# A change to a kernel

A Trainium2 kernel in Tile. Each change is traced through the code before it is run; then its result is given, and at the end why.

## The inputs

From the reference program:

~~~python
D_MODEL = 1024
BATCH = 1
SEQ = 512
DEPTH = 2
N_BRANCH = 4
BRANCH_WIDTH = 256
HEAD_DIM = 64
N_HEADS = BRANCH_WIDTH // HEAD_DIM
MLA_Q_RANK = 256
MLA_KV_RANK = 128
MLA_NOPE_DIM = 64
MLA_ROPE_DIM = 32
MLA_V_DIM = BRANCH_WIDTH // N_HEADS
ROPE_BASE = 10000.0
CONV_CH = BRANCH_WIDTH
CONV_WIDTH = 31
FORGET_BIAS_INIT = 3.0
Q_BLOCK = 128
N_GROUPS = 4
EXPERTS_PER_GROUP = 8
N_EXPERTS = N_GROUPS * EXPERTS_PER_GROUP
TOP_K = 2
EXPERT_FF = 256
ROW_BLOCK = 128
NORM_EPS = 1e-5
IN_SPLITS = (MLA_Q_RANK, MLA_KV_RANK, MLA_ROPE_DIM, 3 * BRANCH_WIDTH, 2 * CONV_CH, 3 * BRANCH_WIDTH, N_HEADS, N_BRANCH * D_MODEL)
N_IN = sum(IN_SPLITS)
kernel_name = 'hybrid_mla_stickbreak_conformer_fox_hiermoe'
~~~

The reference program's inputs, by name, type and shape:

~~~text
x: float32 [1, 512, 1024]
positions: int32 [1, 512]
w_in: float32 [2, 1024, 6564]
b_gate: float32 [2, 4096]
b_forget: float32 [2, 4]
mla_q_norm: float32 [2, 256]
mla_kv_norm: float32 [2, 128]
mla_w_uq: float32 [2, 256, 384]
mla_w_ukv: float32 [2, 128, 512]
conv_w: float32 [2, 31, 256]
conv_b: float32 [2, 256]
conv_ln_g: float32 [2, 256]
conv_ln_b: float32 [2, 256]
w_branch: float32 [2, 4, 256, 1024]
w_o: float32 [2, 1024, 1024]
ln1_g: float32 [2, 1024]
ln1_b: float32 [2, 1024]
w_router_group: float32 [2, 1024, 4]
b_router_group: float32 [2, 4]
w_router_expert: float32 [2, 1024, 32]
b_router_expert: float32 [2, 32]
w_exp_gate: float32 [2, 32, 1024, 256]
w_exp_up: float32 [2, 32, 1024, 256]
w_exp_down: float32 [2, 32, 256, 1024]
ln2_g: float32 [2, 1024]
ln2_b: float32 [2, 1024]
~~~

## The kernel

This version passes the check below. Parts that the changes do not touch are left out, as marked.

~~~python
from contextlib import ExitStack
import ml_dtypes
import numpy as np
import concourse.bass as bass
import concourse.tile as tile
from concourse import mybir
from concourse._compat import with_exitstack
F32 = mybir.dt.float32
F32R = mybir.dt.float32r
BF = mybir.dt.bfloat16
I32 = mybir.dt.int32
U32 = mybir.dt.uint32
AF = mybir.ActivationFunctionType
OP = mybir.AluOpType
AX = mybir.AxisListType
ENG = mybir.EngineType
PSUM = bass.MemoryType.PSUM
DRAM = bass.MemoryType.DRAM
L = 2
S = 512
D = 1024
KD = D // 128
ALPHA = float((2.0 * L) ** 0.25)
EPS = 1e-5
NEG = -1e30
# ... lines 26 to 34 stand in the diff
GC = 1280
TWO_PI_HI = 6.28125
TWO_PI_MID = float(np.float32(2 * np.pi - 6.28125) // np.float32(2.0 ** -20) * 2.0 ** -20)
TWO_PI_LO = float(2 * np.pi - 6.28125 - TWO_PI_MID)
MAGIC = float(1.5 * 2 ** 23)
TO_128 = float(1.5 * 2 ** 30)
class Op:
    def __init__(self, f=None, h=None, l=None):
        self.f, self.h, self.l = f, h, l
    def __getitem__(self, ix):
        g = lambda a: None if a is None else a[ix]
        return Op(g(self.f), g(self.h), g(self.l))
def consts_array():
# ... lines 48 to 59 left out
    c[:, C_MISC + 1] = np.where(i % 32 < 16, -1.0, 1.0)
    c[:, C_MISC + 2] = EPS
    c[:, C_MISC + 3] = np.pi / 2
    c[:, C_MISC + 16:C_MISC + 48] = np.arange(32)
    c[:, C_MISC + 48:C_MISC + 56] = np.arange(8)
    c[:, C_MISC + 4:C_MISC + 12] = 128.0 * np.arange(8)
# ... lines 66 to 71 stand in the diff
    c = [np.eye(128), NEG * (i[None, :] > i[:, None]), NEG * (i[:, None] >= i[None, :]), i[:, None] < i[None, :],
         np.broadcast_to(i, (128, 128))]
    return np.stack(c, axis=1).astype(ml_dtypes.bfloat16)
@with_exitstack
def mixer_moe_kernel(ctx: ExitStack, tc: tile.TileContext, a, out, dbg=None):
    nc = tc.nc
    PE, ACT, DVE, POOL, SP = nc.tensor, nc.scalar, nc.vector, nc.gpsimd, nc.sync
    consts = ctx.enter_context(tc.tile_pool(name="consts", bufs=1))
    small = ctx.enter_context(tc.tile_pool(name="small", bufs=2))
# ... lines 81 to 93 stand in the diff
        inst = ACT.activation(out_, in_, func, **kw)
        if func not in (AF.Copy, AF.Identity, AF.Abs, AF.Square):
            if table["pre"] is not None:
                tc.add_manual_dep(inst.ins, table["pre"].ins.name, order, reason="activation table")
            table["users"].append(inst)
    def use_table(name):
        pre = ACT.preload_act_table_set(name)
        for u in table["users"]:
            tc.add_manual_dep(pre.ins, u.ins.name, order, reason="activation table")
        table["pre"], table["users"] = pre, []
    def pool(name, side="left"):
        p = tc.tile_pool(name=name, bufs=1, side=side, reuse_waits="tile")
        return p, p.__enter__()
    def close(p):
        p.__exit__(None, None, None)
    def mm(o, x, y, start, stop):
        if x.h is not None and y.h is not None:
            PE.matmul(o, x.h, y.h, start=start, stop=False)
            PE.matmul(o, x.h, y.l, start=False, stop=False)
            PE.matmul(o, x.l, y.h, start=False, stop=stop)
        else:
            PE.matmul(o, x.f, y.f, start=start, stop=stop)
# ... lines 116 to 118 left out
    def split(h, l, src, scale=1.0):
        act(h, src, AF.Copy, scale=scale)
        if scale == 1.0:
            DVE.tensor_tensor(l, src, h, op=OP.subtract)
        else:
            DVE.scalar_tensor_tensor(l, src, scale, h, op0=OP.mult, op1=OP.subtract)
    def pbank(tag, bufs):
        return ps.tile([128, 512], F32, name="ps_" + tag, tag=tag, bufs=bufs)
    def ps_mm():
        return pbank("mm", 3)
    def ps_s():
        return pbank("s", 2)
    def ps_t():
        return pbank("t", 1)
    def ps_p():
# ... lines 134 to 151 stand in the diff
            self.fill()
            r = self.have.pop(0)
            self.fill()
            return r
    def split_chunk(pl, src, width, bufs):
        n = src.shape[-1]
# ... lines 158 to 177 left out
    def x_tiles():
        wpool, wts = pool("wts")
        raws = Stream(wts, "raw", MR, 2 * GC)
        xpool, xp = pool("xpool")
        return wpool, wts, raws, xpool, xp.tile([128, KD, S], F32R, name="xh"), xp.tile([128, KD, S], F32R, name="xl")
    def mixer_weights(l):
# ... lines 184 to 190 left out
        last = gates(2)
        srcs += last[:3] + wo[:1] + last[3:] + wo[1:]
        return srcs
    cst = consts.tile([128, NC_COLS], F32, name="cst")
    wpool, wts, raws, xpool, xh, xl = x_tiles()
    for src in mixer_weights(0):
        raws.add(src)
    raws.limit = 1
# ... lines 199 to 201 left out
    for q in range(4):
        raw = sp.tile([128, 1024], F32, name="xraw", bufs=4)
# ... lines 204 to 208 left out
    raws.limit = 1 << 30
    ident = cst[:, C_ID:C_ID + 128]
    neg_suf = cst[:, C_SUF:C_SUF + 128]
# ... lines 212 to 214 left out
    bfc = consts.tile([128, 5, 128], BF, name="bfc")
    SP.dma_start(bfc, a["consts_bf"])
    id_b, caus_b, diag_b, pre_b = (bfc[:, j] for j in range(4))
    suf_r = consts.tile([128, 128], F32R, name="suf_r")
    act(suf_r, neg_suf, AF.Copy)
    ones_b = consts.tile([128, 128], BF, name="ones_b")
# ... lines 221 to 229 stand in the diff
        X = Op(h=xh, l=xl)
        mpool, mp = pool("macc", "right")
        sbw = mp.tile([128, KD, S], F32R, name="sbw", tag="macc")
        ypool, yp = pool("ypool", "right")
        att, ap = pool("att", "right")
        def tmp(name="u", n=S):
# ... lines 236 to 242 left out
        def zgroup(evac, c=256, widths=(128, 128)):
# ... lines 244 to 246 left out
            def col(i):
                def f():
                    p = ps_mm()
                    c0 = sum(widths[:i])
                    group(p[:widths[i]], [(w[0](k, c0, c0 + widths[i]), X[:, k]) for k in range(KD)])
                    evac(i, p)
# ... lines 253 to 259 left out
                def f():
                    p = ps_mm()
                    group(p[:, :256], [(X[:, k, t * 128:(t + 1) * 128], w[0](k, 0, 256)) for k in range(KD)])
                    v_put(v, t, p)
# ... lines 264 to 312 left out
            def __init__(self, v):
                self.v, self.items = v, [(h, kt) for h in range(4) for kt in (3, 2, 1, 0)]
                self.pz, self.e, self.hl, self.at, self.acc, self.py = {}, {}, {}, {}, {}, {}
# ... lines 316 to 350 left out
            def weights(self, i):
                n = S - self.items[i][1] * 128
                self.at[i] = tmp("at")[:, :n]
                act(self.at[i], self.pz.pop(i), AF.Exp)
# ... lines 355 to 457 left out
            def f(c, p):
                for hh in range(2):
                    o, i = dst[2 * c + hh][:64], p[hh * 64:hh * 64 + 64]
                    if eng is ACT:
                        act(o, i, AF.Copy)
                    else:
                        DVE.tensor_copy(o, i)
# ... lines 465 to 488 left out
        halves = slice(0, 64), slice(64, 128)
# ... lines 490 to 544 left out
        raws.queue = SP
# ... lines 546 to 586 left out
            def f():
                if t == 0:
                    mla["wu"] = raws.get()
                p = mla["p"] = ps_mm()
                PE.matmul(p[:, :256], zk[0][0][:, t * 128:(t + 1) * 128], mla["wu"][:, 1280:1536], start=True, stop=True)
                v_put(v, t, p)
            return f
        def mla_k(c):
            def f():
                kh.extend((tmp("kh"), tmp("kh")))
                p = ps_mm()
                PE.matmul(p, mla["wu"][:, 1024 + c * 128:1152 + c * 128], zk[0][0], start=True, stop=True)
                head_evac(DVE, kh)(c, p)
                for h in (2 * c, 2 * c + 1):
                    act(kh[h][64:96], kr, AF.Copy)
# ... lines 602 to 608 left out
            def f():
                mla[j] = tmp("r1")
                DVE.tensor_tensor(mla[j], qmm(2 + j), (cos_t, sin_t)[j], op=OP.mult)
            return f
        def mla_q(c):
            def f():
                qh.extend((tmp("qh"), tmp("qh")))
                head_evac(ACT, qh)(c, qmm(c))
                for h in (2 * c, 2 * c + 1):
                    r = slice(32 * h, 32 * h + 32)
                    DVE.tensor_tensor(qh[h][64:96], mla[0][r], mla[1][r], op=OP.add)
# ... lines 620 to 645 left out
            def __init__(self, evac, c=256, widths=(128, 128)):
                self.evac, self.c, self.widths, self.w = evac, c, widths, []
            def load(self, q):
                def f():
                    if q == 0:
                        self.raw = raws.get()
                    n = self.raw.shape[-1] // 2
                    h, l = split_chunk(wts, self.raw[:, q * n:(q + 1) * n], GC, HLB)
                    self.w.append(Op(h=h.rearrange("p (k c) -> p k c", c=self.c), l=l.rearrange("p (k c) -> p k c", c=self.c)))
                return f
            def unit(self, i, q):
                def f():
                    if q == 0:
                        self.p = ps_mm()
                    c0 = sum(self.widths[:i])
                    for k in range(4):
                        mm(self.p[:self.widths[i]], self.w[q][:, k, c0:c0 + self.widths[i]], X[:, q * 4 + k], q + k == 0, q + k == 4)
# ... lines 663 to 675 left out
        for where, i, f in ((pre, at_k + 2, ksq), (second, at_k + 2, ksum), (mid, at_k + 3, kpow),
                            (pre, at_k + 4, kscale), (mid, at_k + 5, forget_a), (second, at_k + 6, forget_b),
                            (pre, at_k + 7, forget_c), (second, at_k + 7, forget_d), (pre, at_k + 8, forget_e),
                            (pre, at_q + 4, qsq), (second, at_q + 4, qsum), (mid, at_q + 5, qpow),
                            (mid, at_q + 6, qscale)):
            where[i].append(f)
        at = max(at_k + 6, 10)
# ... lines 683 to 685 left out
        at = max(at + 1, at_q + 6)
# ... lines 687 to 721 left out
        po = []
# ... lines 723 to 746 left out
        R = routing(rp)
# ... lines 748 to 761 left out
        ws = rp.tile([128, 2, 36], F32, name="ws")
        st, mv, pw, pc, pl, xt = {}, {}, {}, {}, {}, {}
# ... lines 764 to 767 left out
                st[t] = small.tile([128, 2, 6], F32, name="st", bufs=4)
# ... lines 769 to 800 left out
        def affine(t, eng=POOL, queue=POOL):
# ... lines 802 to 843 left out
        manual = tc.manual_schedule()
# ... lines 845 to 876 left out
        project(3, 4, KD)
        logits(1)
        R.choose(1)
        R.count(0)
        R.count(1)
# ... lines 882 to 903 stand in the diff
        raw_columns(3, 1)
        raw_router(3, 0)
        raw_router(3, 1)
        raw_affine(3)
        logits(2)
        raw_logits(3)
        R.choose(2, 3)
        R.count(2)
        R.count(3)
# ... lines 913 to 919 stand in the diff
        def __init__(self, rp):
            U = lambda name, shape, dt=F32: rp.tile([128] + list(shape), dt, name=name)
            T = lambda name, shape, dt=F32: small.tile([128] + list(shape), dt, name=name, bufs=1)
            self.lg = T("lg", [4, 40])
            DVE.memset(self.lg[:, :, 36:], NEG)
            self.g8, self.e8 = T("g8", [4, 8]), T("e8", [4, 8])
# ... lines 926 to 934 stand in the diff
            for t in ts:
                DVE.max(self.g8[:, t], lg[:, t, 32:])
            for t in ts:
                DVE.max_index(self.gi[:, t], self.g8[:, t], lg[:, t, 32:])
            for t in ts:
# ... lines 940 to 954 left out
        def count(self, t):
            ob = self.ob[:, 0, t]
            if t == 0:
                self.pr = ps_p()
            prv = self.pr[:, :128].rearrange("p (t e) -> p t e", e=NE)
            PE.matmul(prv[:, t], pre_b, ob, start=t == 0, stop=False, skip_group_check=True)
            if t < 3:
                PE.matmul(prv[:, t + 1:], ones_b, bc(ob[:, None], [128, 3 - t, NE]), start=False, stop=False,
                          skip_group_check=True)
            PE.matmul(prv, ones_b, bc(self.ob[:, 1, t, None], [128, 4, NE]), start=False, stop=t == 3,
                      skip_group_check=True)
# ... lines 966 to 969 left out
        def slots(self, rp, scratch):
            T = lambda name, shape, dt=F32: rp.tile([128] + list(shape), dt, name=name)
            num8 = cst[:, C_MISC + 4:C_MISC + 12]
            tokid = cst[:, C_MISC + 56:C_MISC + 64].rearrange("p (w t) -> p w t", t=4)
            io = bfc[:, 4]
            prv = self.pr[:, :128].rearrange("p (t e) -> p t e", e=NE)
            cnb = self.cnb = small.tile([128, 128], F32, name="cnb", bufs=1)
            self.totals()
            ACT.copy(cnb[:32], self.pc[:32])
            pst = ps_t()
            PE.matmul(pst[:, 0:32], cnb[:32], cst[:32, C_PRE:C_PRE + 32], start=True, stop=True)
            PE.matmul(pst[:, 32:64], cnb[:32], ident[:32, :32], start=True, stop=True)
            prod = scratch[:, :8 * NE].rearrange("p (q t e) -> p q t e", t=4, e=NE)
            DVE.tensor_tensor(prod, self.oo, bc(prv[:, None], [128, 2, 4, NE]), op=OP.mult)
            slot = T("slot", [2, 4])
# ... lines 985 to 991 stand in the diff
            DVE.scalar_tensor_tensor(hone.rearrange("p q t h -> p (q t) h"),
                                     bc(hi.rearrange("p q t o -> p (q t) o"), [128, 8, 8]), TO_128,
                                     bc(num8[:, None, :], [128, 8, 8]), op0=OP.subtract, op1=OP.is_equal)
            hval = T("hval", [2, 4, 2, 8], BF)
            for w in range(2):
# ... lines 997 to 999 left out
            for q in range(2):
                for t in range(4):
                    DVE.tensor_scalar(rone[:, q, t], io, low[:, q, t:t + 1], 0.0, op0=OP.add, op1=OP.is_equal)
                    for w in range(2):
                        PE.matmul(pt_[:, :8], rone[:, q, t], hval[:, q, t, w], start=q + t + w == 0,
# ... lines 1005 to 1018 stand in the diff
            ACT.preload_act_table_set("exp_and_others")
            table.update(pre=None, users=[])
            act(self.ge, self.ge, AF.Exp)
# ... lines 1022 to 1114 stand in the diff
            sg = xb.tile([128, 256], F32, name="sg", tag="sg", bufs=2)
            act(sg, p[:, :256], AF.Silu)
            DVE.tensor_tensor(sg, sg, p[:, 256:512], op=OP.mult)
            s_["sg"] = sg
        def hidden_t(key):
            s_ = st[key]
            pt = ps_t()
            for c in range(2):
                PE.transpose(pt[:, c * 128:(c + 1) * 128], s_["sg"][:, c * 128:(c + 1) * 128], ident)
# ... lines 1124 to 1160 stand in the diff
                SP.dma_start(dst, x1_dram[t * 256:(t + 1) * 256].rearrange("(t p) d -> p t d", p=128))
            elif name == "ln":
                ln.append(dst)
                SP.dma_start(dst[:, 0], a["ln2_g"][l:l + 1].to_broadcast([128, D]))
                SP.dma_start(dst[:, 1], a["ln2_b"][l:l + 1].to_broadcast([128, D]))
            else:
# ... lines 1167 to 1191 stand in the diff
                p = (ps_p() if hf else ps_y()) if j % 2 else ps_s()
                for k in range(4):
                    PE.transpose(p[:, k * 128:(k + 1) * 128], gs[j][:, (hf * 4 + k) * 128:(hf * 4 + k + 1) * 128],
                                 ident)
                (ACT.copy if hf or j in ONACT else DVE.tensor_copy)(xs[:, hf * 4:hf * 4 + 4, j * 128:(j + 1) * 128],
# ... lines 1197 to 1264 stand in the diff
        yt, mv, pt = [], [], {}
        scrap = []
        def add(t, q):
            DVE.scalar_tensor_tensor(x2[t], yt[t][:, q], (w1, w2)[q][:, t], x2[t], op0=OP.mult, op1=OP.add)
        def stats(t):
# ... lines 1270 to 1276 left out
            st = small.tile([128, 2, 6], F32, name="st", bufs=4)
# ... lines 1278 to 1303 left out
        def lows(t):
            for hf in range(2):
                o = (slice(None), slice(hf * 4, hf * 4 + 4), slice(t * 128, (t + 1) * 128))
                DVE.tensor_tensor(dst[2][o], pt[t][hf].rearrange("p (k c) -> p k c", c=128), dst[1][o], op=OP.subtract)
        def values(t, j):
            group(ready[j * 2 + t // 2][:, t % 2 * 256:t % 2 * 256 + 256],
                  [(X[:, k, t * 128:(t + 1) * 128], wv[j](k, 0, 256)) for k in range(KD)])
        with tc.manual_schedule():
# ... lines 1312 to 1323 stand in the diff
                for src in mixer_weights(l + 1)[2:]:
                    raws.add(src)
                raws.queue = POOL
                raws.fill()
                wv = [split_group(wts, nxt[n], 256) for n in range(2)]
                X = Op(h=dst[1], l=dst[2])
# ... lines 1330 to 1361 left out
    for l in range(L):
        if l == 0:
            par = par0
        else:
            par = small.tile([128, NP_COLS], F32, name="par")
            SP.dma_start(par, a["params"][l])
        DVE.tensor_scalar(par[:, P_GB:P_GB + 32], par[:, P_GB:P_GB + 32], 0.5, None, op0=OP.mult)
        moved = moe(l, *mixer(l, wpool, wts, raws, xpool, xh, xl, par, ready))
        if l + 1 < L:
            wpool, wts, raws, xpool, xh, xl = x_tiles()
        ready = combine(l, (raws, xh, xl, wts, par), *moved)
        close(moved[-1])
def layout(inp):
    g = {k: np.asarray(v) for k, v in inp.items()}
    c = np.ascontiguousarray
    w = g["w_in"].reshape(L, KD, 128, -1).transpose(0, 2, 1, 3)
    cols = lambda lo, hi: c(w[..., lo:hi]).reshape(L, 128, -1)
    gates = w[..., 2468:].reshape(L, 128, KD, 4, 4, 256).transpose(0, 3, 4, 1, 2, 5)
    wbr = g["w_branch"].reshape(L, 4, 2, 128, 4, 256).transpose(0, 1, 4, 3, 2, 5)
    wg = np.concatenate([gates, wbr], axis=4).reshape(L, 4, 4, 128, 10 * 256)
# ... lines 1382 to 1389 left out
    col = lambda v, n: v.reshape(L, n, 128).transpose(0, 2, 1)
# ... lines 1391 to 1404 left out
    kp = lambda v: v.reshape(L, NE, KD, 128, 256).transpose(0, 1, 3, 2, 4)
# ... lines 1406 to 1439 left out
~~~

## The check

Each version is built for the chip and then run in the instruction-level simulator with its race detector on. The run must end, and the outputs must be finite and agree with the reference within bounds. A version can fail by a data race, a semaphore race, a deadlock, NaN or inf, wrong values, a read of memory that it has not written, or a refusal by the build. The simulator fills memory that was never written with NaN and refuses most reads of bytes that still belong to an earlier tile. Tile gives a tile its slot at its first write; tiles of one tag take their slots in the order in which the code first writes them, while other ready work may be reordered; a deadlock over slots is found when the kernel is built.

## Change 1, to the kernel above

~~~diff
--- before.py
+++ after.py
@@ -26,9 +26,15 @@
 NE = 32
 SLOTS = 1024
 CAP = 128
+HALF = 64
+LEAD, WIDE = 4, 4
+UNITS = (NE - WIDE) // 2 + WIDE
+OVER = 16
+NO_ROW = 2048.0
 BOUND = "offsets follow from counts of the router's choices, which add up to the number of slots"
 C_ID, C_SUF, C_STRICT, C_STEP, C_PRE, C_MISC = 0, 128, 256, 384, 896, 928
-NC_COLS = C_MISC + 64
+C_KEY, C_KEYC, C_WIN, C_UNIT, C_ROW = C_MISC + 64, C_MISC + 96, C_MISC + 97, C_MISC + 101, C_MISC + 138
+NC_COLS = C_ROW + 9
 P_GB, P_CW, P_CB, P_CG, P_CBETA, P_QN, P_KN, P_FB, P_L1G, P_L1B, P_L2G, P_L2B = (
     0, 32, 94, 96, 98, 100, 102, 103, 104, 112, 120, 128)
 NP_COLS = 136
@@ -66,6 +72,14 @@
     c[:, C_MISC + 56:C_MISC + 60] = i[:, None]
     c[:, C_MISC + 60:C_MISC + 64] = 128.0 * np.arange(4)
     c[:, C_MISC + 12:C_MISC + 16] = np.arange(4)
+    e = np.arange(NE)
+    key = np.where(e < LEAD, 2.0 ** 20 * (LEAD - e), 0) + NE - 1 - e
+    c[:, C_KEY:C_KEY + NE] = key
+    c[:NE, C_KEYC] = key
+    c[:, C_WIN:C_WIN + 4] = CAP * np.arange(4)
+    c[:, C_UNIT:C_UNIT + UNITS + OVER] = CAP * np.arange(UNITS + OVER)
+    c[:, C_ROW:C_ROW + 8] = NO_ROW - 128.0 * np.arange(8)
+    c[:, C_ROW + 8] = -i
     return c
 def consts_bf_array():
     i = np.arange(128)
@@ -81,13 +95,14 @@
     ps = ctx.enter_context(tc.tile_pool(name="ps", bufs=2, space=PSUM))
     dram = ctx.enter_context(tc.tile_pool(name="dram", bufs=1, space=DRAM))
     MR, HLB, UB = 2, 4, 28
-    ER, HG = 11, 4
-    ROWS, PRE, N_T0 = 48, 9, 42
-    LOADS = {6: ("x1",), 5: ("x1",), 4: ("nxt",), 3: ("nxt",), 2: ("ln",)}
-    LOADS_END = {6: ("x1",), 5: ("x1",), 4: ("ln",)}
+    ER, ER2 = 11, 4
+    N_T0 = 42
+    LOADS = {4: ("x1",), 3: ("x1", "nxt"), 2: ("nxt", "ln")}
+    LOADS_END = {4: ("x1",), 3: ("x1",), 2: ("ln",)}
     FILL, ROPE_AT = "kqag", 5
     ONACT, DVE_STATS = (), ((0,), (3,))
     HOT = POOL
+    assert UNITS + OVER <= C_ROW - C_UNIT
     order = mybir.DependencyInfo(mybir.DependencyClass.NoSync, mybir.DependencyReason.DATA)
     table = dict(pre=None, users=[])
     def act(out_, in_, func, **kw):
@@ -134,18 +149,38 @@
         return pbank("p", 1)
     def ps_y():
         return pbank("y", 1)
+    class Ring:
+        def __init__(self, first, n):
+            self.parts, self.at = [(first, n)], 0
+        def more(self, pl, n):
+            assert self.at <= self.parts[0][1]
+            self.parts.append((pl, n))
+        def last(self, shape, name):
+            pl, n = self.parts[0]
+            return pl.tile(shape, F32, name=name, tag="er0", bufs=n)
+        def tile(self, shape, name):
+            at = self.at % sum(n for _, n in self.parts)
+            self.at += 1
+            for i, (pl, n) in enumerate(self.parts):
+                if at < n:
+                    return pl.tile(shape, F32, name=name, tag="er%d" % i, bufs=n)
+                at -= n
     class Stream:
         def __init__(self, pl, tag, bufs, width):
             self.pl, self.tag, self.bufs, self.width = pl, tag, bufs, width
             self.todo, self.have, self.issued, self.limit, self.queue = [], [], 0, 1 << 30, SP
         def add(self, src):
             self.todo.append(src)
+        def buffer(self):
+            return self.pl.tile([128, self.width], F32, name=self.tag, tag=self.tag, bufs=self.bufs)
         def fill(self):
             while self.todo and len(self.have) < self.bufs - 1 and self.issued < self.limit:
                 self.issued += 1
                 src = self.todo.pop(0)
+                if callable(src):
+                    src = src()
                 n = src.shape[-1]
-                r = self.pl.tile([128, self.width], F32, name=self.tag, tag=self.tag, bufs=self.bufs)
+                r = self.buffer()
                 self.queue.dma_start(r[:, :n], src)
                 self.have.append(r[:, :n])
         def get(self):
@@ -221,9 +256,11 @@
     DVE.memset(ones_b, 1.0)
     ones_n = consts.tile([128, 128], F32, name="ones_n")
     DVE.memset(ones_n, -1.0)
+    one_c = consts.tile([128, 1], F32, name="one_c")
+    DVE.memset(one_c, 1.0)
     x_dram = dram.tile([S, D], F32, name="x_dram")
     x1_dram = dram.tile([S, D], F32, name="x1_dram")
-    ys_dram = dram.tile([SLOTS + CAP, D], F32, name="ys_dram")
+    ys_dram = dram.tile([SLOTS, D], F32, name="ys_dram")
     cos_t = consts.tile([128, S], F32, name="cos_t")
     sin_t = consts.tile([128, S], F32, name="sin_t")
     def mixer(l, wpool_, wts, raws, xpool, xh, xl, par, ready):
@@ -882,22 +919,24 @@
         for p in (fpool, ypool, mpool):
             close(p)
         epool, ep = pool("est", "right")
-        est = Stream(ep, "er", ER, 2048)
-        for e in range(NE):
-            for c in range(2):
-                est.add(a["w_gu"][l, e, :, c * 2048:(c + 1) * 2048])
-            if e == 1 or e > 2:
-                est.add(a["w_dn"][l, max(e - 2, 0)])
-        for e in range(NE - 2, NE):
-            est.add(a["w_dn"][l, e])
+        R.ep = ep
+        ring = Ring(ep, ER)
+        est = Stream(ep, "er", ER + ER2 - 1, 2048)
+        est.buffer = lambda: ring.tile([128, 2048], "er")
         gs = []
-        est.queue = SP
-        for n in (PRE - 2, PRE):
-            g = ep.tile([128, 2, D], F32, name="g", tag="er", bufs=ER)
+        for n in range(2):
+            g = ring.tile([128, 2, D], "g")
             DVE.memset(g[:, 0, :1], 0.0)
             gs += [g[:, 0], g[:, 1]]
-            est.limit = n
-            est.fill()
+        for e in range(0, LEAD, 2):
+            for c in range(2):
+                for j in range(2):
+                    est.add(a["w_gu"][l, e + j, :, c * 2048:(c + 1) * 2048])
+        for j in range(2):
+            est.add(a["w_dn"][l, j])
+        est.queue = SP
+        est.limit = ER - 2
+        est.fill()
         evac(3, 1, pw.pop(3))
         raw_stats(3)
         router(2)
@@ -913,7 +952,7 @@
         toki = R.slots(rp, lng)
         for p in (rpool, wpool_):
             close(p)
-        return R, toki, manual, epool, ep, est, gs
+        return R, toki, manual, epool, ring, est, gs
     def bc(x, shape):
         return x.to_broadcast(shape)
     class routing:
@@ -926,9 +965,8 @@
             self.gi, self.ei = U("gi", [4, 8], U32), U("ei", [4, 8], U32)
             self.gsel, self.ml = U("gsel", [4, 4]), U("ml", [2, NE])
             self.oo, self.lt, self.ob = U("oo", [2, 4, NE], BF), U("lt", [2, 4, NE], BF), U("ob", [2, 4, NE], BF)
-            self.regs = T("regs", [84], I32)[:1]
+            self.regs = T("regs", [100], I32)[:1]
             DVE.memset(self.regs, 0)
-            self.sloti = small.tile([128, 2, 4], I32, name="sloti")
         def choose(self, *ts):
             num4, num32 = cst[:, C_MISC + 12:C_MISC + 16], cst[:, C_MISC + 16:C_MISC + 48]
             lg = self.lg
@@ -985,7 +1023,6 @@
             DVE.tensor_reduce(slot, prod, axis=AX.X, op=OP.add)
             hi = T("hi", [2, 4, 1])
             DVE.tensor_scalar(hi[:, :, :, 0], slot, 63.5, TO_128, op0=OP.subtract, op1=OP.add)
-            ACT.copy(self.sloti, slot)
             low = T("low", [2, 4])
             DVE.scalar_tensor_tensor(low, hi[:, :, :, 0], TO_128, slot, op0=OP.subtract, op1=OP.subtract)
             hone = T("hone", [2, 4, 8])
@@ -1005,14 +1042,115 @@
                                   stop=q + t + w == 5)
             toki = small.tile([128, 8], I32, name="toki")
             DVE.tensor_copy(toki, pt_[:, :8])
-            self.slot, self.pst = slot, pst
+            self.pst = pst
+            self.prs = self.ep.tile([128, 4, NE], F32, name="prs", bufs=1)
+            ACT.copy(self.prs, prv)
+            self.oos = self.ep.tile([128, 2, 4, NE], BF, name="oos", bufs=1)
+            DVE.tensor_copy(self.oos, self.oo)
             return toki
+        def plan(self):
+            T = lambda name, n: self.kp.tile([128, n], F32, name=name, bufs=1)
+            tb, c = self.tb, self.cnb[:NE, 0:1]
+            off_r, cnt_r = tb[:NE, 0], tb[:NE, 1]
+            io = cst[:NE, C_MISC + 16:C_MISC + 48]
+            col = T("plan", 16)[:NE]
+            rank, full, cap, base, off, exc, nwin, ovw, end, ecol = (col[:, j:j + 1] for j in range(10))
+            vb = col[:, 10:11]
+            rows = col[:, 11:14]
+            m32 = T("m32", NE)[:NE]
+            key = T("key", NE)[:NE]
+            keyc = T("keyc", 1)[:NE]
+            DVE.scalar_tensor_tensor(key, cnt_r, 32.0, cst[:NE, C_KEY:C_KEY + NE], op0=OP.mult, op1=OP.add)
+            DVE.scalar_tensor_tensor(keyc, c, 32.0, cst[:NE, C_KEYC:C_KEYC + 1], op0=OP.mult, op1=OP.add)
+            DVE.tensor_scalar(m32, key, keyc, None, op0=OP.is_gt)
+            DVE.tensor_reduce(rank, m32, axis=AX.X, op=OP.add)
+            perm = T("perm", NE)[:NE]
+            DVE.tensor_scalar(perm, io, rank, None, op0=OP.is_equal)
+            DVE.tensor_tensor(m32, cnt_r, neg_suf[:NE, :NE], op=OP.mult)
+            DVE.tensor_reduce(off, m32, axis=AX.X, op=OP.add)
+            DVE.scalar_tensor_tensor(off, off, -1.0, c, op0=OP.mult, op1=OP.subtract)
+            DVE.tensor_scalar(base, rank, float(LEAD), 0.0, op0=OP.subtract, op1=OP.max)
+            DVE.tensor_scalar(full, base, float(WIDE), float(HALF), op0=OP.min, op1=OP.mult)
+            DVE.scalar_tensor_tensor(base, rank, float(HALF), full, op0=OP.mult, op1=OP.add)
+            DVE.tensor_scalar(cap, rank, float(LEAD), float(HALF), op0=OP.is_ge, op1=OP.mult)
+            DVE.tensor_scalar(full, rank, float(LEAD + WIDE), None, op0=OP.is_lt)
+            DVE.tensor_tensor(cap, cap, full, op=OP.mult)
+            DVE.tensor_scalar(cap, cap, float(HALF), None, op0=OP.add)
+            DVE.tensor_tensor(exc, c, cap, op=OP.subtract)
+            w4 = T("w4", 4)[:NE]
+            DVE.tensor_scalar(w4, cst[:NE, C_WIN:C_WIN + 4], exc, None, op0=OP.is_lt)
+            DVE.tensor_reduce(nwin, w4, axis=AX.X, op=OP.add)
+            DVE.tensor_copy(ecol, cst[:NE, C_MISC + 56:C_MISC + 57])
+            p = ps_t()
+            PE.matmul(p[:NE, 128:129], cst[:NE, C_PRE:C_PRE + NE], nwin, start=True, stop=True)
+            PE.matmul(p[0:1, 0:NE], ecol, perm, start=True, stop=True)
+            PE.matmul(p[0:1, NE:2 * NE], off, perm, start=True, stop=True)
+            DVE.tensor_copy(self.regs[:, 0:2 * NE], p[0:1, 0:2 * NE])
+            DVE.tensor_copy(ovw, p[:NE, 128:129])
+            DVE.tensor_tensor(end, ovw, nwin, op=OP.add)
+            sel, s2 = T("sel", OVER)[:NE], T("sel2", OVER)[:NE]
+            DVE.tensor_scalar(sel, io[:, :OVER], ovw, None, op0=OP.is_ge)
+            DVE.tensor_scalar(s2, io[:, :OVER], end, None, op0=OP.is_lt)
+            DVE.tensor_tensor(sel, sel, s2, op=OP.mult)
+            DVE.tensor_tensor(rows[:, 1:2], off, cap, op=OP.add)
+            DVE.scalar_tensor_tensor(vb, ovw, -float(CAP), rows[:, 1:2], op0=OP.mult, op1=OP.add)
+            DVE.tensor_tensor(rows[:, 0:1], base, off, op=OP.subtract)
+            DVE.tensor_tensor(rows[:, 2:3], cap, base, op=OP.add)
+            DVE.scalar_tensor_tensor(rows[:, 2:3], ovw, float(CAP), rows[:, 2:3], op0=OP.mult, op1=OP.subtract)
+            DVE.tensor_scalar(rows[:, 2:3], rows[:, 2:3], float(UNITS * CAP), None, op0=OP.add)
+            dg = self.kp.tile([128, 3, NE], F32, name="dg", bufs=1)[:NE]
+            for k in range(3):
+                DVE.tensor_scalar(dg[:, k], ident[:NE, :NE], rows[:, k:k + 1], -1.0, op0=OP.mult, op1=OP.mult)
+            p = ps_t()
+            PE.matmul(p[0:1, 0:OVER], ecol, sel, start=True, stop=True)
+            PE.matmul(p[0:1, OVER:2 * OVER], vb, sel, start=True, stop=True)
+            PE.matmul(p[0:1, 2 * OVER:2 * OVER + 1], nwin, one_c[:NE], start=True, stop=True)
+            PE.matmul(p[:, 128:128 + 3 * NE], ones_n[:NE], dg.rearrange("p k e -> p (k e)"), start=True, stop=True)
+            self.ovp = p
+        def rows(self):
+            p = self.ovp
+            T = lambda name, shape, dt=F32: self.kp.tile([128] + list(shape), dt, name=name, bufs=1)
+            bt = T("bt", [3, NE])
+            ov = T("ov", [2 * OVER + 1])[:1]
+            DVE.tensor_copy(bt, p[:, 128:128 + 3 * NE].rearrange("p (k e) -> p k e", e=NE))
+            DVE.tensor_copy(ov, p[0:1, 0:2 * OVER + 1])
+            DVE.tensor_tensor(ov[:, OVER:2 * OVER], ov[:, OVER:2 * OVER], cst[:1, C_UNIT:C_UNIT + OVER], op=OP.add)
+            DVE.tensor_copy(self.regs[:, 2 * NE:2 * NE + 2 * OVER + 1], ov)
+            o, q = T("rowo", [4, NE]), T("rowq", [4, NE])
+            row = lambda k: bc(bt[:, k:k + 1], [128, 4, NE])
+            DVE.tensor_tensor(o, self.prs, row(1), op=OP.is_ge)
+            DVE.tensor_tensor(o, o, row(2), op=OP.mult)
+            DVE.tensor_tensor(q, self.prs, row(0), op=OP.add)
+            DVE.tensor_tensor(o, o, q, op=OP.add)
+            prod = T("rowp", [2, 4, NE])
+            DVE.tensor_tensor(prod, self.oos, bc(o[:, None], [128, 2, 4, NE]), op=OP.mult)
+            row8 = T("row8", [2, 4])
+            DVE.tensor_reduce(row8, prod, axis=AX.X, op=OP.add)
+            n = UNITS + OVER
+            hi, low = T("rhi", [8, 1]), T("rlow", [8])
+            r8 = row8.rearrange("p q t -> p (q t)")
+            DVE.tensor_scalar(hi[:, :, 0], r8, 63.5, TO_128, op0=OP.subtract, op1=OP.add)
+            DVE.scalar_tensor_tensor(low, hi[:, :, 0], TO_128, r8, op0=OP.subtract, op1=OP.subtract)
+            hone = T("rhone", [8, n], BF)
+            DVE.scalar_tensor_tensor(hone, bc(hi, [128, 8, n]), TO_128,
+                                     bc(cst[:, None, C_UNIT:C_UNIT + n], [128, 8, n]), op0=OP.subtract, op1=OP.is_equal)
+            hv = T("rhv", [2, 8, n], BF)
+            DVE.tensor_tensor(hv[:, 0], hone, bc(cst[:, C_ROW:C_ROW + 8, None], [128, 8, n]), op=OP.mult)
+            DVE.tensor_scalar(hv[:, 1], hone, cst[:, C_ROW + 8:C_ROW + 9], None, op0=OP.mult)
+            one = T("rone2", [8, 128], BF)
+            p = ps_t()
+            for j in range(8):
+                DVE.tensor_scalar(one[:, j], bfc[:, 4], low[:, j:j + 1], 0.0, op0=OP.add, op1=OP.is_equal)
+                for w in range(2):
+                    PE.matmul(p[:, :n], one[:, j], hv[:, w, j], start=j + w == 0, stop=j + w == 8)
+            rowi = self.kp.tile([128, n], I32, name="rowi")
+            DVE.tensor_scalar(rowi, p[:, :n], -1.0, NO_ROW, op0=OP.mult, op1=OP.add)
+            self.rowi = rowi
         def weigh(self):
-            tb = self.tb = small.tile([128, 2, NE], F32, name="tb", bufs=1)
+            tb = self.tb = self.kp.tile([128, 2, NE], F32, name="tb", bufs=1)
             DVE.tensor_copy(tb, self.pst[:, :64].rearrange("p (q e) -> p q e", e=NE))
-            DVE.tensor_copy(self.regs[:, 0:64], tb[0:1].rearrange("p q e -> p (q e)"))
-            self.ge = small.tile([128, 4, 4], F32, name="ge", bufs=1)
-            self.d2 = small.tile([128, 4, 1], F32, name="d2", bufs=1)
+            self.ge = self.kp.tile([128, 4, 4], F32, name="ge", bufs=1)
+            self.d2 = self.kp.tile([128, 4, 1], F32, name="d2", bufs=1)
             DVE.tensor_tensor(self.ge, self.lg[:, :, 32:36], bc(self.g8[:, :, 0:1], [128, 4, 4]), op=OP.subtract)
             DVE.tensor_tensor(self.d2, self.e8[:, :, 1:2], self.e8[:, :, 0:1], op=OP.subtract)
         def weigh_exp(self):
@@ -1022,93 +1160,71 @@
             act(self.d2, self.d2, AF.Exp)
             ACT.preload_act_table_set("silu_and_others")
             table.update(users=[])
-    def route_late(R, keep):
-        T = lambda name, shape, dt=F32: keep.tile([128] + list(shape), dt, name=name)
-        regs, cnb, tb = R.regs, R.cnb, R.tb
-        io32 = cst[:, C_MISC + 16:C_MISC + 48]
-        num8 = cst[:, C_MISC + 48:C_MISC + 56]
-        ge, d2 = R.ge, R.d2
+    def moe(l, R, toki, manual, epool, ring, est, gs):
+        regs = R.regs
+        spool, sp_ = pool("spool", "right")
+        xs = sp_.tile([128, KD, SLOTS + CAP], F32, name="xs")
+        ering, er2 = pool("est2")
+        ring.more(er2, ER2)
+        apool, xa = pool("xa")
+        bpool, xb = pool("xb")
+        R.kp = xb
+        st = {}
+        nxt = []
         w1 = small.tile([128, 4, 1], F32, name="w1")
         w2 = small.tile([128, 4, 1], F32, name="w2")
-        nvb = keep.tile([128, 2, 128], F32, name="nvb", tag="jb")
-        tn = T("tn", [2, NE])
-        def a_():
-            DVE.tensor_scalar(nvb[:32, 0], cnb[:32], float(CAP), None, op0=OP.is_gt)
-            for q in (2, 3):
-                DVE.tensor_scalar(nvb[:32, 1], cnb[:32], float(q * CAP), None, op0=OP.is_gt)
-                DVE.tensor_tensor(nvb[:32, 0], nvb[:32, 0], nvb[:32, 1], op=OP.add)
-        def b_():
-            p = ps_p()
-            PE.matmul(p[:, 0:32], nvb[:32, 0], cst[:32, C_PRE:C_PRE + 32], start=True, stop=True)
-            PE.matmul(p[:, 32:64], nvb[:32, 0], ident[:32, :32], start=True, stop=True)
-            gsum = T("gsum", [4, 1])
-            DVE.tensor_reduce(gsum[:, :, 0], ge, axis=AX.X, op=OP.add)
-            DVE.tensor_scalar(w1, d2, 1.0, None, op0=OP.add)
-            DVE.tensor_tensor(w1, w1, gsum, op=OP.mult)
-            DVE.reciprocal(w1, w1)
-            DVE.tensor_tensor(w2, d2, w1, op=OP.mult)
-            DVE.tensor_copy(tn, p[:, :64].rearrange("p (q e) -> p q e", e=NE))
-        lim = T("lim", [NE])
-        ja = T("ja", [8, NE])
-        jb = T("jb", [8, NE])
-        sel = T("sel", [8, NE])
-        ov = T("ov", [2, 8])
-        B3 = [1, 8, NE]
-        j8 = bc(num8[:1, :, None], B3)
-        def c_():
-            DVE.tensor_tensor(lim[:1], tn[:1, 0], tn[:1, 1], op=OP.add)
-            DVE.tensor_copy(regs[:, 64:65], lim[:1, 31:32])
-            DVE.tensor_tensor(ja[:1], j8, bc(tn[:1, 0:1, :], B3), op=OP.subtract)
-        def d_():
-            DVE.tensor_tensor(jb[:1], bc(lim[:1, None, :], B3), j8, op=OP.is_gt)
-            DVE.tensor_scalar(sel[:1], ja[:1], 0.0, None, op0=OP.is_ge)
-        def e_():
-            DVE.tensor_tensor(sel[:1], sel[:1], jb[:1], op=OP.mult)
-            DVE.tensor_scalar(ja[:1], ja[:1], -float(CAP), -float(CAP), op0=OP.mult, op1=OP.add)
-        def f_():
-            DVE.tensor_tensor(ja[:1], ja[:1], bc(tb[:1, 0:1, :], B3), op=OP.add)
-            DVE.tensor_tensor(jb[:1], sel[:1], bc(io32[:1, None, :], B3), op=OP.mult)
-        def g_():
-            DVE.tensor_tensor(ja[:1], ja[:1], bc(tb[:1, 1:2, :], B3), op=OP.add)
-            DVE.tensor_reduce(ov[:1, 1], jb[:1], axis=AX.X, op=OP.add)
-        def h_():
-            DVE.tensor_tensor(ja[:1], ja[:1], sel[:1], op=OP.mult)
-            DVE.tensor_reduce(ov[:1, 0], ja[:1], axis=AX.X, op=OP.add)
-            DVE.tensor_copy(regs[:, 66:82], ov[:1].rearrange("p a b -> p (a b)"))
-        return w1, w2, [a_, b_, c_, d_, e_, f_, g_, h_]
-    def moe(l, R, toki, manual, epool, ep, est, gs):
-        regs, sloti = R.regs, R.sloti
-        spool, sp_ = pool("spool", "right")
-        xs = sp_.tile([128, KD, SLOTS + CAP], F32, name="xs")
-        apool, xa = pool("xa")
-        kpool, keep = pool("keep")
-        bpool, xb = pool("xb")
-        st = {}
-        late = []
-        raws = {}
-        splits = {}
-        nxt = []
-        def weights(key, c, src=None):
-            if src is None:
-                if c % 2 == 0:
-                    raws[key, c // 2] = est.get()
-                src = raws[key, c // 2][:, c % 2 * 1024:c % 2 * 1024 + 1024]
-            h = xa.tile([128, 1024], F32R, name="gh", tag="gh", bufs=HG)
-            lo = xa.tile([128, 1024], F32R, name="gl", tag="gl", bufs=HG)
-            split(h, lo, src)
-            splits[key, c] = Op(h=h.rearrange("p (k n) -> p k n", n=512), l=lo.rearrange("p (k n) -> p k n", n=512))
-        def window(key, sl):
-            xw = xa.tile([128, 2, KD, CAP], F32R, name="xw", tag="xw", bufs=2)
-            split(xw[:, 0], xw[:, 1], xs[:, :, sl])
-            st[key] = dict(X=Op(h=xw[:, 0], l=xw[:, 1]))
-        def gemm(key, c):
-            s_ = st[key]
+        def val(col, engines, hi):
+            return nc.values_load(regs[0:1, col], engines=engines, min_val=0, max_val=hi,
+                                  skip_runtime_bounds_check_because=BOUND)
+        def at(j, engines):
+            return val(j, engines, NE - 1)
+        units = [(r, r + 1) for r in range(0, LEAD, 2)]
+        pairs = [(r, r + 1) for r in range(LEAD + WIDE, NE, 2)]
+        for i in range(WIDE):
+            units += [(LEAD + i,)] + pairs[i * len(pairs) // WIDE:(i + 1) * len(pairs) // WIDE]
+        wide = lambda u: len(units[u]) == 1
+        row0 = lambda r: r * HALF + HALF * min(max(r - LEAD, 0), WIDE)
+        def expert(r, what, c):
+            if r < LEAD:
+                return a[what][l, r, :, c * 2048:(c + 1) * 2048]
+            def f():
+                e = val(slice(r, r + 1), (ENG.SP,), NE - 1)
+                return a[what][l][bass.ds(e, 1), :, c * 2048:(c + 1) * 2048].rearrange("o p c -> p (o c)")
+            return f
+        for i, u in enumerate(units):
+            if i >= LEAD // 2:
+                for c in range(2):
+                    for r in u:
+                        est.add(expert(r, "w_gu", c))
+                for r in units[i - 1]:
+                    est.add(expert(r, "w_dn", 0))
+        for r in units[-1]:
+            est.add(expert(r, "w_dn", 0))
+        def halves(u):
+            return [slice(0, CAP)] if wide(u) else [slice(0, HALF), slice(HALF, CAP)]
+        def window(u, at0=None):
+            xw = xa.tile([128, KD, CAP], F32, name="xw", tag="xw", bufs=2)
+            if at0 is not None:
+                DVE.tensor_copy(xw[:, :, at0[1]], xs[:, :, at0[0]])
+                st[u] = dict(X=xw)
+                return
+            for j in range(2):
+                eng, op = ((ENG.DVE, DVE.tensor_copy), (ENG.Activation, ACT.copy))[j]
+                r, plus = (units[u][0], j * HALF) if wide(u) else (units[u][j], 0)
+                off = val(slice(NE + r, NE + r + 1), (eng,), SLOTS)
+                op(xw[:, :, j * HALF:(j + 1) * HALF], xs[:, :, bass.ds(off + plus if plus else off, HALF)])
+            st[u] = dict(X=xw)
+        def gemm(u, c):
+            s_ = st[u]
             if c == 0:
                 s_["p"] = ps_mm()
-            w = splits.pop((key, c))
-            for kk in range(2):
-                k = c * 2 + kk
-                mm(s_["p"], s_["X"][:, k], w[:, kk], k == 0, k == KD - 1)
+                s_["w"] = []
+            if c % 2 == 0:
+                s_["w"] = [est.get().rearrange("p (k n) -> p k n", n=512) for r in units[u]]
+            for k in (2 * c, 2 * c + 1):
+                for h, w in zip(halves(u), s_["w"]):
+                    PE.matmul(s_["p"][h], s_["X"][:, k, h], w[:, k % 4], start=k == 0, stop=k == KD - 1,
+                              skip_group_check=True)
         def hidden(key):
             s_ = st[key]
             p = s_["p"]
@@ -1124,37 +1240,39 @@
             ht = xb.tile([128, 2, 128], F32, name="ht", tag="ht", bufs=2)
             act(ht, pt[:, :256].rearrange("p (c n) -> p c n", n=128), AF.Copy)
             s_["ht"] = ht
-        def down(key, off, cnt, raw=None):
-            s_ = st.pop(key)
-            w = (raw or est.get()).rearrange("p (c n) -> p c n", n=D)
+        def evict(ob, hf, p):
+            if hf:
+                DVE.tensor_copy(ob[:, 512:], p)
+            else:
+                table["last"] = ACT.activation(ob[:, :512], p, AF.Copy)
+        def scatter(ob, idx):
+            POOL.indirect_dma_start(out=ys_dram[:, :], out_offset=bass.IndirectOffsetOnAxis(ap=idx, axis=0),
+                                    in_=ob, in_offset=None, bounds_check=SLOTS - 1, oob_is_err=False)
+        def down(u):
+            s_ = st.pop(u)
+            ws = [est.get().rearrange("p (c n) -> p c n", n=D) for r in units[u]]
             ob = xb.tile([128, D], F32, name="ob", tag="ob", bufs=2)
             for hf in range(2):
                 p = ps_s()
                 for c in range(2):
-                    PE.matmul(p, s_["ht"][:, c], w[:, c, hf * 512:(hf + 1) * 512], start=c == 0, stop=c == 1)
-                if hf:
-                    DVE.tensor_copy(ob[:, 512:], p)
-                else:
-                    table["last"] = ACT.activation(ob[:, :512], p, AF.Copy)
-            if cnt is None:
-                SP.dma_start(ys_dram[bass.ds(off, CAP)], ob)
-            else:
-                SP.dma_start(ys_dram[bass.ds(off, ROWS)], ob[:ROWS])
-                late.append((off, cnt, ob))
-        def write_late():
-            if late:
-                off, cnt, ob = late.pop()
-                SP.dma_start(ys_dram[bass.ds(off + ROWS, CAP - ROWS)], ob[ROWS:], cond=cnt > ROWS)
-        def val(col, engines, hi):
-            return nc.values_load(regs[0:1, col], engines=engines, min_val=0, max_val=hi,
-                                  skip_runtime_bounds_check_because=BOUND)
-        def start(e):
-            window(e, bass.ds(val(slice(e, e + 1), (ENG.DVE, ENG.Activation), SLOTS), CAP))
+                    for h, w in zip(halves(u), ws):
+                        PE.matmul(p[h], s_["ht"][:, c, h], w[:, c, hf * 512:(hf + 1) * 512], start=c == 0, stop=c == 1,
+                                  skip_group_check=True)
+                evict(ob, hf, p)
+            i = row0(units[u][0]) // CAP
+            scatter(ob, R.rowi[:, i:i + 1])
+        def weigh():
+            gsum = small.tile([128, 4, 1], F32, name="gsum", bufs=1)
+            DVE.tensor_reduce(gsum[:, :, 0], R.ge, axis=AX.X, op=OP.add)
+            DVE.tensor_scalar(w1, R.d2, 1.0, None, op0=OP.add)
+            DVE.tensor_tensor(w1, w1, gsum, op=OP.mult)
+            DVE.reciprocal(w1, w1)
+            DVE.tensor_tensor(w2, R.d2, w1, op=OP.mult)
         x1, ln = [], []
         def last_loads(name):
             if name == "nxt" and l + 1 == L:
                 return
-            dst = ep.tile([128, 2, D], F32, name=name, tag="er", bufs=ER)
+            dst = ring.last([128, 2, D], name)
             if name == "x1":
                 t = len(x1)
                 x1.append(dst)
@@ -1167,25 +1285,17 @@
                 dst = dst.rearrange("p a d -> p (a d)")
                 SP.dma_start(dst, mixer_weights(l + 1)[len(nxt)])
                 nxt.append(dst)
-        def finish(e):
-            down(e, val(slice(e, e + 1), (ENG.SP,), SLOTS), val(slice(32 + e, 33 + e), (ENG.SP,), SLOTS))
         gs += [xb.tile([128, D], F32, name="g", tag="ob", bufs=2) for j in range(2)] + gs[:2]
         def gather(j):
             POOL.indirect_dma_start(out=gs[j], out_offset=None, in_=x1_dram[:, :],
                                     in_offset=bass.IndirectOffsetOnAxis(ap=toki[:, j:j + 1], axis=0),
                                     bounds_check=S - 1, oob_is_err=False)
-        if dbg is not None and l == 0:
-            SP.dma_start(dbg["regs"], regs)
-            SP.dma_start(dbg["sloti"], sloti)
+        est.limit = LEAD * 2 + 2
+        est.fill()
         for j in range(6):
             gather(j)
         R.weigh()
-        chunks = [(e, c) for e in range(NE) for c in range(4)]
-        def feed():
-            if chunks:
-                weights(*chunks.pop(0))
-        for _ in range(HG):
-            feed()
+        R.plan()
         R.weigh_exp()
         for j in range(8):
             for hf in range(2):
@@ -1197,68 +1307,67 @@
                                                                     p.rearrange("p (k c) -> p k c", c=128))
             if j < 2:
                 gather(j + 6)
-            if j == 0:
-                window(0, slice(0, CAP))
             if j == 1:
                 POOL.memset(xs[:, :, SLOTS:], 0.0)
                 est.limit = 1 << 30
                 est.fill()
-                est.queue = SP
-            if 1 <= j <= 4:
-                gemm(0, j - 1)
-                feed()
-            if j == 5:
-                hidden(0)
-            if j == 6:
-                hidden_t(0)
-        start(1)
-        finish(0)
-        start(2)
+        window(0)
+        window(1)
+        R.rows()
+        weigh()
         for c in range(4):
-            gemm(1, c)
-            feed()
-        w1, w2, extra = route_late(R, keep)
-        hidden(1)
-        for e in range(1, NE):
-            if e + 2 < NE:
-                start(e + 2)
+            gemm(0, c)
+        hidden(0)
+        for u in range(UNITS):
+            if u + 2 < UNITS:
+                window(u + 2)
             for c in range(4):
-                if e + 1 < NE:
-                    gemm(e + 1, c)
-                feed()
+                if u + 1 < UNITS:
+                    gemm(u + 1, c)
                 if c == 1:
-                    hidden_t(e)
-                    write_late()
-            if e + 1 < NE:
-                hidden(e + 1)
-            finish(e)
-            if e >= 2 and extra:
-                extra.pop(0)()
-            for name in (LOADS_END if l + 1 == L else LOADS).get(NE - e, ()):
+                    hidden_t(u)
+            if u + 1 < UNITS:
+                hidden(u + 1)
+            down(u)
+            for name in (LOADS_END if l + 1 == L else LOADS).get(UNITS - u, ()):
                 last_loads(name)
-        write_late()
         for t in range(2):
             act(x1[t], x1[t], AF.Copy, scale=ALPHA)
         manual.__exit__(None, None, None)
-        nv = nc.values_load(regs[0:1, 64:65], min_val=0, max_val=7, skip_runtime_bounds_check_because=BOUND)
+        nv = nc.values_load(regs[0:1, 2 * NE + 2 * OVER:2 * NE + 2 * OVER + 1], min_val=0, max_val=OVER,
+                            skip_runtime_bounds_check_because=BOUND)
         with tc.For_i(0, nv, 1) as j:
-            v = val(bass.ds(j + 66, 1), (ENG.DVE, ENG.Activation, ENG.SP), SLOTS)
-            ev = val(bass.ds(j + 74, 1), (ENG.SP,), NE - 1)
-            window("o", bass.ds(v, CAP))
+            v = val(bass.ds(j + 2 * NE + OVER, 1), (ENG.DVE,), SLOTS)
+            ev = val(bass.ds(j + 2 * NE, 1), (ENG.SP,), NE - 1)
+            xw = xa.tile([128, KD, CAP], F32, name="xw", tag="xw", bufs=2)
+            DVE.tensor_copy(xw, xs[:, :, bass.ds(v, CAP)])
+            oi = xb.tile([128, 1], I32, name="oi")
+            DVE.tensor_copy(oi, R.rowi[:, bass.ds(j + UNITS, 1)])
+            p = ps_mm()
             for c in range(4):
-                src = xa.tile([128, 1024], F32, name="orw", tag="gh", bufs=HG)
-                SP.dma_start(src, a["w_gu"][l][bass.ds(ev, 1), :, c * 1024:(c + 1) * 1024].rearrange("o p c -> p (o c)"))
-                weights("o", c, src)
-                gemm("o", c)
+                w = xa.tile([128, 2, 512], F32, name="ow", tag="xw", bufs=2)
+                SP.dma_start(w.rearrange("p k n -> p (k n)"),
+                             a["w_gu"][l][bass.ds(ev, 1), :, c * 1024:(c + 1) * 1024].rearrange("o p c -> p (o c)"))
+                for k in range(2):
+                    PE.matmul(p, xw[:, 2 * c + k], w[:, k], start=c + k == 0, stop=c + k == 4)
+            st["o"] = dict(p=p)
             hidden("o")
             hidden_t("o")
-            raw = xa.tile([128, 2048], F32, name="xw", tag="xw", bufs=2)
-            SP.dma_start(raw, a["w_dn"][l][bass.ds(ev, 1)].rearrange("o p c -> p (o c)"))
-            down("o", v, None, raw)
-        for p in (bpool, kpool, apool, spool):
+            ht = st.pop("o")["ht"]
+            po = [ps_s(), ps_s()]
+            for c in range(2):
+                w = xa.tile([128, D], F32, name="ow", tag="xw", bufs=2)
+                SP.dma_start(w, a["w_dn"][l][bass.ds(ev, 1), :, c * D:(c + 1) * D].rearrange("o p c -> p (o c)"))
+                for hf in range(2):
+                    PE.matmul(po[hf], ht[:, c], w[:, hf * 512:(hf + 1) * 512], start=c == 0, stop=c == 1)
+            ob = xb.tile([128, D], F32, name="ob", tag="ob", bufs=2)
+            for hf in range(2):
+                evict(ob, hf, po[hf])
+            scatter(ob, oi)
+        for p in (bpool, apool, ering, spool):
             close(p)
-        return w1, w2, sloti, x1, ln[0], nxt, ep, epool
-    def combine(l, dst, w1, w2, sloti, xp, ln, nxt, ep, epool):
+        return w1, w2, x1, ln[0], nxt, ring, epool
+    def combine(l, dst, w1, w2, xp, ln, nxt, ring, epool):
         last = l == L - 1
         lng, lnb = ln[:, 0], ln[:, 1]
         x2 = [xp[t // 2][:, t % 2] for t in range(4)]
@@ -1312,12 +1421,9 @@
             pre = ACT.preload_act_table_set("sqrt_and_others")
             tc.add_manual_dep(pre.ins, table["last"].ins.name, order, reason="activation table")
             for t in range(4):
-                yt.append(ep.tile([128, 2, D], F32, name="y", tag="er", bufs=ER))
-                for q in range(2):
-                    POOL.indirect_dma_start(out=yt[t][:, q], out_offset=None, in_=ys_dram[:SLOTS],
-                                            in_offset=bass.IndirectOffsetOnAxis(ap=sloti[:, q, t:t + 1], axis=0),
-                                            bounds_check=SLOTS - 1, oob_is_err=False)
-            scrap.append(ep.tile([128, D], F32, name="scrap", tag="er", bufs=ER))
+                yt.append(ring.last([128, 2, D], "y"))
+                SP.dma_start(yt[t], ys_dram.rearrange("(q t p) d -> t p q d", p=128, t=4)[t])
+            scrap.append(ring.last([128, D], "scrap"))
             ready = []
             if not last:
                 raws, wts = dst[0], dst[3]
~~~

### Trace

1. Hunks in order.
 - Constants: HALF, LEAD, WIDE, UNITS, OVER, NO_ROW, and new `cst` columns KEY, KEYC, WIN, UNIT, ROW.
 - Tuning names: ROWS, PRE and HG go; ER2 and new LOADS come.
 - `Ring` (tags er0, er1); `Stream.buffer` and callable sources; `one_c`; `ys_dram` cut to 1024 rows.
 - Mixer tail: ring, `gs`, first loads.
 - Routing: `regs` grows to 100, `sloti` goes, `prs`/`oos` are copied into `ep`; new `plan` and `rows`.
 - `moe`: 18 units, F32 matmuls, scatter through `R.rowi`, overflow loop.
 - `combine`: plain loads of `ys_dram`.

2. Constants. UNITS = 14 + 4 = 18, and UNITS + OVER = 34 against C_ROW - C_UNIT = 37. KEY takes 64..95, KEYC 96, WIN 97..100, UNIT 101..134 and ROW 138..146, with NC_COLS ending after that. `regs` needs 2*32 + 33 = 97 of 100. These fit.

3. Rank. `key` = 32*count + 31 - e, plus 2^20*(4-e) for e < 4. The maximum is about 4.2 million, below 2^24, so exact. 32*1024 is below 2^20, so ranks 0..3 are experts 0..3, which the static `a[what][l, r, ...]` requires. All keys are distinct, so `perm` is a permutation. `off` is -sum(cnt*neg_suf) - c. That is an exclusive prefix if row p of `neg_suf` holds -1 for n <= p; its contents are in left-out lines, and a matrix that yields suffix sums as lhsT has that form.

4. Capacities. Rank 2 has base 128, cap 64. Rank 4 has base 256, cap 128. Rank 8 has base 8*64 + 256 = 768, cap 64. `row0` gives the same values, so unit (8,9) is column 6. Rank 31 has base 2240, ending at 2304 = 18*128. Does overflow fit OVER? Every extra window needs more than 64 rows in its expert, so 1024 choices give at most 15 windows. Per expert, counts up to 512 give exc <= 448, hence four windows, and WIN has four entries.

5. Row map. Normal: pr - off + base. Overflow adds 128*ovw - cap - base + 18*128, giving 2304 + 128*ovw + (pr-off-cap). `hi` uses ulp 128 at 1.5*2^30; a row 128k+m gives m-63.5 within ±63.5, so it rounds to 128k. `low` is -m. `hv` holds 2048-128j and -p; both are exact in bf16 (1152 is 9*128). The accumulation starts at j+w=0 and stops only at j=7,w=1. `rowi` = 128j+p, or 2048 for an empty row, which the bound 1023 skips. With j = 4q+t this matches `"(q t p) d -> t p q d"`. Every one of the 1024 rows is written once, so the reads in `combine` meet no unwritten row and no index within the bound repeats within a scatter.

6. PSUM in plan. `weigh` reads `pst` before the first `ps_t()` of `plan`. That tile is read into `regs` and `ovw` before the second. The second, `ovp`, lives through the transpose loop, which uses only `ps_p`, `ps_y` and `ps_s`; `rows()` copies it out before its own `ps_t()`, and `hidden_t` comes later. Several `start=True` matmuls share that bank, but the Trainium skill's PSUM page says only bits are cleared, and each is a complete single matmul. No deadlock.

7. `prs`. `ACT.copy(self.prs, prv)` comes after the `pt_` matmuls. Could `pt_` be the single `ps_p` buffer? Its allocation is left out. It cannot be `ps_t`, since `pst` is still held. Nothing printed places it in `ps_p`, so no fault is established; this remains a residual risk.

8. Paired matmuls. `p[h]` starts at 0 or 64 with M = 64, K = 128. Each half has its own `start=k==0`. First-matmul clearing covers bank × quadrants written (PSUM page), so partitions 0-63 and 64-127 are independent although interleaved in one bank. Row tiles do not differ. Operands are F32, not the F32R of the old split. The page's remark about forced col_grp concerns float32r. `w[:, k % 4]` matches 4 k-slices of 512 per tile, reloaded at c = 0 and 2.

9. Stream order. Queued: gu0(4), gu1(4), dn0(2), then gu2(2), dn1(2), gu3(4), dn2(1), and so on. Consumed: gemm(0), gemm(1), down(0), gemm(2), down(1). They agree. The last unit's `w_dn` is added after the loop, so the total is 10+56+2+4+22+2 = 96.

10. Ring. `gs` takes positions 0,1; nine loads take 2..10; `at` = 11 passes the assert. The tenth goes to 11 in er1, and the fill at j==1 takes 12..14, reaching 13 held. These include rank 4's dynamic loads; `regs` was filled by `plan` earlier. Position 15 comes only in gemm(0), in code order after the last transpose of `gs`. In a paired get, B's refill n reuses n-15 while A = n-14 and B = n-13 are unread: exactly 15 live, and n-15's matmuls were already issued. No cycle.

11. Tail of ring. After down(14), 14 tiles remain, 13 held: at 84..96, nine of them in er0. `x1` takes the tenth er0 slot, and at 97 (position 7, er0) takes the eleventh. After down(15), live er0 is x1 plus 90..97, nine; x1 and nxt fill eleven. After down(16) there are five, plus nxt and ln. At the end 2+2+1+4+1 = 10 fit in 11. This closes.

12. Windows. Rows reach at most 1024+64+64 = 1152, inside `xs`; columns beyond SLOTS are memset at j==1. DVE and ACT write disjoint halves of `xw`, each with its own register load. Overflow start is off+cap+128*(j-ovw) < 1024, also inside.

13. Overflow loop. `xw` holds one of two "xw" slots while four `ow` tiles pass. Does w1 have to take `xw`'s slot? Slots come from a free pool, not a forced rotation; w0's slot is free after its two matmuls, and first writes follow code order, so w1 gets it. In the down phase `xw` is released. `po` takes both "s" banks. `bass.ds(j + UNITS, 1)` reaches 33 of 34.

14. Space. The old tail was about 88 (er) + 36 (xs) + 48 (xa) + 3.5 (keep) + 12 (xb) KiB. The new one is 89 + 36 + 32 (er1) + 8 + about 20, slightly smaller. Pools close bpool, apool, ering on the left and spool on the right, in stack order; `ring.last` touches only `ep` afterwards.

15. New names. `R.kp = xb` precedes `weigh`; `R.ep` precedes `slots`; `R.ge`, `R.d2` are exponentiated before `weigh()`. Tuples of `mixer`, `moe` and `combine` match. The scatter reads SBUF and writes DRAM from POOL, with whole-tensor output, so `combine`'s SP loads are ordered behind it by Tile's dependency. This matters because the DMA page gives no order between DMAs without a completion wait.

16. Weighing. No fault follows from the printed lines. The riskiest new access is the scatter into `ys_dram` and its direct read; the row map of step 5 and the tracked `out=ys_dram[:, :]` close it. The unseen bank of `pt_` is the leftover doubt. The forecast is a pass.

Verdict before the run: it passes the check (chance of passing: 75 in 100).

### Result

The version passed the check. It also gave the right result on a Trainium2 chip.

## Why change 1 passed

A near version was refused by the build:

~~~text
ValueError: Not enough space for pool "xpool" with 32 kb per partition, max_allocated=0 in MemoryType.SB. There was 12.46875 kb per partition left
  Pool allocated at kernel.py:121
  line 1536, in kernel: mixer_moe_kernel(tc, aps, out)
~~~

From that version to this one (the hunks that bear on the fault; 3 others are left out):

~~~diff
--- before.py
+++ after.py
@@ -156,4 +156,7 @@
             assert self.at <= self.parts[0][1]
             self.parts.append((pl, n))
+        def last(self, shape, name):
+            pl, n = self.parts[0]
+            return pl.tile(shape, F32, name=name, tag="er0", bufs=n)
         def tile(self, shape, name):
             at = self.at % sum(n for _, n in self.parts)
@@ -1265,5 +1273,5 @@
             if name == "nxt" and l + 1 == L:
                 return
-            dst = ring.tile([128, 2, D], name)
+            dst = ring.last([128, 2, D], name)
             if name == "x1":
                 t = len(x1)
@@ -1357,8 +1365,8 @@
                 evict(ob, hf, po[hf])
             scatter(ob, oi)
-        for p in (bpool, apool, spool):
+        for p in (bpool, apool, ering, spool):
             close(p)
-        return w1, w2, x1, ln[0], nxt, ring, (ering, epool)
-    def combine(l, dst, w1, w2, xp, ln, nxt, ring, epools):
+        return w1, w2, x1, ln[0], nxt, ring, epool
+    def combine(l, dst, w1, w2, xp, ln, nxt, ring, epool):
         last = l == L - 1
         lng, lnb = ln[:, 0], ln[:, 1]
@@ -1414,7 +1422,7 @@
             tc.add_manual_dep(pre.ins, table["last"].ins.name, order, reason="activation table")
             for t in range(4):
-                yt.append(ring.tile([128, 2, D], "y"))
+                yt.append(ring.last([128, 2, D], "y"))
                 SP.dma_start(yt[t], ys_dram.rearrange("(q t p) d -> t p q d", p=128, t=4)[t])
-            scrap.append(ring.tile([128, D], "scrap"))
+            scrap.append(ring.last([128, D], "scrap"))
             ready = []
             if not last:
@@ -1469,6 +1477,5 @@
             wpool, wts, raws, xpool, xh, xl = x_tiles()
         ready = combine(l, (raws, xh, xl, wts, par), *moved)
-        for p in moved[-1]:
-            close(p)
+        close(moved[-1])
 def layout(inp):
     g = {k: np.asarray(v) for k, v in inp.items()}
~~~

The place where the near version was refused is SBUF, at a pool opened on the left side. `Ring` gains a second part: `ering, er2 = pool("est2")` with ER2 = 4 tiles of 2048 F32, so 32 KiB per partition. The next layer's `x_tiles()` then needs `xpool`: `xh` and `xl`, 8*512*4 bytes each, together 32 KiB.

The near version returned `(ering, epool)` and closed both after `combine`. `x_tiles()` runs before `combine`, so `ering` still occupied its 32 KiB, and the build refused "xpool" with 12.46875 KiB left. The message names the pool, and its figures fit: giving back 32 KiB leaves 44.46875, and 12.46875 would remain after `xpool`.

This version closes `for p in (bpool, apool, ering, spool)` at the end of `moe`. That is allowed because `ring.last` puts `x1`, `nxt`, `ln`, `y` and `scrap` under tag "er0" in `ep` only, so nothing alive past `moe` sits in `est2`. Er0's 11 slots suffice: 2 `x1`, 2 `nxt`, 1 `ln`, 4 `y` and 1 `scrap` make 10, and during the last units the still-held stream tiles leave the slots needed.

The rule, that a pool holds its space until closed, comes from the message and code.

The trace in hindsight. The forecast was right. Step 14 decided it in part: it names the close order and that `ring.last` "touches only `ep` afterwards". It compares only the expert phase, though, and never sets the left side against the next `x_tiles()`, where the near version was refused. Step 11's slot counts recount correctly, ending at 10 of 11.

Steps 3 and 7 rested on left-out lines (`neg_suf`, the bank of `pt_`); step 13's slot choice in the overflow loop was inferred. The pass shows that no fault arose from these on the check's inputs. Whether the overflow loop ran at all there is not printed.

To carry over. When a pool is added beside an existing ring, add up the space at each pool opened while it is still open, here `xpool` before `combine`, and check that every tile alive past the close lies in another pool.
